# Hybrid block: bidirectional retention and gated convolution, merged, projected and normalised

A Trainium2 kernel in Tile, and a series of changes to it. Each change is traced through the code, then its result is given.

The kernel transposes and RMS-normalises a 512 × 2048 input, multiplies it by slices of `w_in`, builds a rotary retention branch and a gated convolution branch, merges them through `w_branch`, and ends with `w_out`, a residual and a final norm. Every weight slice is an entry of `pieces`; `run` (for a few slices the setup code) loads it and splits it into high and low float32r parts; `run` issues its matmuls with three products per pair, and calls a post function (`out_tile` for `w_out`) on the last slice of a group. After each piece `run` also executes one list from `background`, which is how the retention steps of eight heads are spread among the value and up-projection groups. Intermediate results go through DRAM tiles such as `v_d`, `ret_d` and `conv_d`, and SBUF tiles of one tag share slots, for example three for `T` and one for `h1`, `br0` and `y`. Tile derives the waits from the order in which the code names reads and writes.

## The inputs

The reference program's inputs, by name, type and shape:

~~~text
x: float32 [1, 512, 2048]
norm_gain: float32 [1, 2048]
w_in: float32 [1, 2048, 12288]
decay_logit_fwd: float32 [1, 8]
decay_logit_bwd: float32 [1, 8]
ret_gn_gain: float32 [1, 1024]
conv_w: float32 [1, 3, 1024]
w_branch: float32 [1, 2, 1024, 2048]
w_out: float32 [1, 2048, 2048]
final_gain: float32 [2048]
~~~

## The kernel

This version passes the check below.

~~~python
from contextlib import ExitStack
import numpy as np
import concourse.bass as bass
import concourse.tile as tile
from concourse import mybir
from concourse.masks import make_identity
from concourse._compat import with_exitstack
F32 = mybir.dt.float32
F32R = mybir.dt.float32r
I32 = mybir.dt.int32
AF = mybir.ActivationFunctionType
ALU = mybir.AluOpType
PSUM = bass.MemoryType.PSUM
P = 128
S = 512
D = 2048
H = 8
KT = D // P
NT = S // P
BW = 1024
EPS = 1e-6
TW = S + (NT - 1) * P
OFF = (NT - 1) * P
@with_exitstack
def hybrid_block_kernel(
    ctx: ExitStack,
    tc: tile.TileContext,
    x: bass.AP,
    norm_gain: bass.AP,
    w_in: bass.AP,
    logit_f: bass.AP,
    logit_b: bass.AP,
    gn_gain: bass.AP,
    conv_w: bass.AP,
    w_branch: bass.AP,
    w_out: bass.AP,
    final_gain: bass.AP,
    rope: bass.AP,
    out: bass.AP,
):
    nc = tc.nc
    xs = x[0].rearrange("(t p) d -> t p d", p=P)
    outs = out[0].rearrange("(t p) d -> t p d", p=P)
    const = ctx.enter_context(tc.tile_pool(name="const", bufs=1))
    big = ctx.enter_context(tc.tile_pool(name="big", bufs=1))
    tpp = ctx.enter_context(tc.tile_pool(name="tp", bufs=3, reuse_waits="tile"))
    WF = 7 * 256
    dr = ctx.enter_context(tc.tile_pool(name="dr", bufs=1, space=bass.MemoryType.DRAM))
    psx = ExitStack()
    pools = {"ps": psx.enter_context(tc.tile_pool(name="psA", bufs=2, space=PSUM))}
    def acc_tile():
        return pools["ps"].tile([P, 2, S], F32, name="acc", tag="acc")
    def T():
        return tpp.tile([P, 2, S], F32, name="T", tag="T")
    warm = const.tile([P, 1], F32, name="warm")
    nc.gpsimd.memset(warm, 0.0)
    nc.scalar.activation(warm, warm, AF.Copy)
    NG, GG, CW = KT, BW // P, 3 * BW // P
    NROW = GG + CW
    colp = const.tile([P, NG + NROW], F32, name="colp")
    lg = const.tile([P, 2, H], F32, name="lg")
    XC = D // S
    ssx = const.tile([P, NT, XC], F32, name="ssx")
    gate_d = dr.tile([2, KT, P, S], F32, name="gate_d")
    ret_d = dr.tile([GG, P, S], F32, name="ret_d")
    conv_d = dr.tile([GG, P, S], F32, name="conv_d")
    m1_d = dr.tile([KT, P, S], F32, name="m1_d")
    k_d = dr.tile([H, P, S], F32, name="k_d")
    q_d = dr.tile([H, P, S], F32, name="q_d")
    g_d = dr.tile([H, P, S], F32, name="g_d")
    v_d = dr.tile([H // 2, P, NT * 2 * P], F32, name="v_d")
    a21_d = dr.tile([2, KT // 2, P, 256], F32R, name="a21_d")
    hx = ExitStack()
    rsx = ExitStack()
    rsp = rsx.enter_context(tc.tile_pool(name="rsp", bufs=1, side="right", reuse_waits="tile"))
    rsrow = rsp.tile([P, S], F32, name="rsrow")
    rot = rsp.tile([P, 2, S], F32, name="rot")
    pools["wp"] = hx.enter_context(tc.tile_pool(name="wp", bufs=3, side="right", reuse_waits="tile"))
    RS = -8192.0
    def rsqrt_col(pool, a, y, t):
        nc.vector.tensor_scalar(
            y.bitcast(I32), a.bitcast(I32), -0.5, float(0x5F3759DF), op0=ALU.mult, op1=ALU.add
        )
        s = 1.0
        for _ in range(3):
            nc.vector.scalar_tensor_tensor(t, y, a, y, op0=ALU.mult, op1=ALU.mult)
            nc.vector.scalar_tensor_tensor(y, t, -3.0 * s * s, y, op0=ALU.add, op1=ALU.mult)
            s *= -2.0 * s * s
        assert s == RS
    pieces = []
    fin = {}
    state = {"loaded": 0, "split": 0, "used": 0, "full": False, "banks": 0, "limit": 0}
    def pin(ins):
        if not state["full"]:
            tc.keep_in_program_order(ins)
    def load(pc, lo=0, hi=None):
        a, b = pc["dims"]
        if lo == 0:
            if pc.get("x4"):
                pc["F"] = fin["lr"].tile([P, WF], F32, name="raw", tag="raw4")
            else:
                pc["F"] = pools["wp"].tile([P, pools.get("WF", WF)], F32, name="raw", tag="raw", bufs=3)
            pc["raw"] = pc["F"][:, : a * b].rearrange("p (a b) -> p a b", a=a)
        pin(nc.sync.dma_start(out=pc["raw"][:, lo:hi], in_=pc["src"][:, lo:hi]))
    def split(pc, lo=0, hi=None):
        a, b = pc["dims"]
        if lo == 0:
            fl = []
            for n, k in (("whi", 3), ("wlo", 2)):
                if pc.get("last", 8) < 8 - k:
                    fl.append(fin[n][pc["last"]])
                else:
                    fl.append(pools["wp"].tile([P, pools.get("WF", WF)], F32R, name=n, tag=n, bufs=k))
            if pc.get("forms"):
                sums(pc)
                pc["w"] = fl
                split_to(fl[0], fl[1], pc["F"])
                return
            pc["w"] = [f[:, : a * b].rearrange("p (a b) -> p a b", a=a) for f in fl]
        split_to(pc["w"][0][:, lo:hi], pc["w"][1][:, lo:hi], pc["raw"][:, lo:hi])
    def sums(pc):
        f = pc["F"]
        low = f[:, 0:512].rearrange("p (r c x) -> p r c x", r=2, c=2)
        b12 = f[:, 512:1024].rearrange("p (r c x) -> p r c x", r=2, c=2)[:, :, 1, :]
        s = f[:, 1024:].rearrange("p (f r x) -> p f r x", f=3, r=2)
        b21, b22 = low[:, :, 0, :], low[:, :, 1, :]
        diag = bass.AP(b22.tensor, b22.offset, [b22.ap[0], [256, 2], [384, 2], [1, P]])
        both21 = b21.unsqueeze(2).broadcast_to([P, 2, 2, P])
        nc.vector.tensor_tensor(s[:, 0:2].rearrange("p f r x -> p r f x"), diag, both21, op=ALU.add)
        nc.vector.tensor_tensor(b21, s[:, 1], b22, op=ALU.add)
        nc.vector.tensor_tensor(s[:, 2], b21, b12, op=ALU.add)
    def split_to(hi, lo, src):
        pin(nc.scalar.activation(hi, src, AF.Copy))
        pin(nc.vector.tensor_tensor(lo, src, hi.bitcast(F32), op=ALU.subtract))
    def mm3(acc, l, r, start, stop, **kw):
        (lh, ll), (rh, rl) = l, r
        pin(nc.tensor.matmul(acc, lh, rh, start=start, stop=False, **kw))
        pin(nc.tensor.matmul(acc, lh, rl, start=False, stop=False, **kw))
        pin(nc.tensor.matmul(acc, ll, rh, start=False, stop=stop, **kw))
    background = []
    def split_upto(n):
        while state["split"] < min(n, state["limit"]):
            split(pieces[state["split"]])
            state["split"] += 1
    def run(upto):
        while state["used"] < upto:
            i = state["used"]
            while state["loaded"] < min(i + 4, state["limit"]):
                load(pieces[state["loaded"]])
                state["loaded"] += 1
            split_upto(i + (3 if i >= XC - 1 else 1))
            pieces[i]["use"](pieces[i])
            state["used"] += 1
            if background:
                for f in background.pop(0):
                    f()
    win = w_in[0].rearrange("(k p) c -> p k c", p=P)
    def group(src, nk, rhs, post, mid=None, ahead=None):
        st = {}
        for q in range(nk // 4):
            def use(pc, q=q):
                if q == 0:
                    st["acc"] = acc_tile()
                    if ahead:
                        ahead()
                wh, wl = pc["w"]
                first = bool(mid) and q == 0
                for n in range(8):
                        j, k = (n % 2, n // 2) if first else (n // 4, n % 4)
                        kt = 4 * q + k
                        c = slice(j * P, (j + 1) * P)
                        for t, r in rhs(kt):
                            mm3(
                                st["acc"][:, j, t : t + r.shape[2]],
                                (wh[:, k, c], wl[:, k, c]),
                                (r[:, 0], r[:, 1]),
                                kt == 0,
                                kt == nk - 1,
                                skip_group_check=True,
                            )
                        if n == 1 and mid:
                            mid(q)
                if q == nk // 4 - 1:
                    post(st["acc"])
            pieces.append({"dims": (4, 256), "src": src[:, 4 * q : 4 * q + 4, :], "use": use})
    def group_s(src, post):
        st = {}
        order = [
            (0, 0, "b11", "d4"), (0, 1, "b12", "a11"), (1, 1, "b22", "a12"), (1, 0, "u", "a22"),
            (3, 0, "z", "a7"), (3, 1, "w", "d6"), (2, 0, "v", "a1"),
        ]
        seen = [next(i for i, o in enumerate(order) if o[0] == b) for b in range(4)]
        for q in range(KT // 4):
            def use(pc, q=q):
                if q == 0:
                    tiles = [fin["p4"].tile([P, 2, S], F32, name="acc", tag="acc") for _ in range(2)]
                    st["acc"] = tiles if state["banks"] else tiles[::-1]
                    state["banks"] += 1
                for n, (bank, half, b, a) in enumerate(order):
                    acc = st["acc"][bank // 2][:, bank % 2, half * 256 : half * 256 + 256]
                    for r in range(2):
                        x = token_form(a, q + 4 * r)
                        mm3(
                            acc,
                            [weight_form(w, b, r) for w in pc["w"]],
                            (x[:, 0], x[:, 1]),
                            q == 0 and r == 0 and n in seen,
                            q == KT // 4 - 1 and r == 1,
                            skip_group_check=True,
                        )
                if q == KT // 4 - 1:
                    post(combine(*st["acc"]))
            rows = src.rearrange("p (i q) c -> p i q c", q=4)[:, :, q, :]
            pieces.append({"dims": (4, 256), "src": rows, "use": use, "forms": True})
    def weight_form(w, name, r):
        at = {"v": 0, "b22": 128, "b11": 512, "b12": 640}
        if name in at:
            o = 256 * r + at[name]
        else:
            o = 1024 + 256 * "zuw".index(name) + 128 * r
        return w[:, o : o + 128]
    def token_form(name, j):
        if name in ("a11", "a12", "a22"):
            return h_part(j + 8 * (name[2] == "1"), 256 * (name[1] == "2"))
        i = ("d6", "d4", "a1", "a7").index(name)
        return part["forms"][j % 4][:, :, j // 4, i, :]
    def combine(x, y):
        t = T()
        flat = t.rearrange("p j (i s) -> p (j i) s", i=2)
        halves = lambda v: v.rearrange("p (i s) -> p i s", i=2)
        o = state["banks"] % 2 * 2 * S
        s, d = [halves(fin["sd"][:, o + i * S : o + i * S + S]) for i in range(2)]
        nc.scalar.activation(s, halves(x[:, 0, :]), AF.Copy)
        back = x[:, 1, :]
        back = bass.AP(back.tensor, back.offset + 256, [back.ap[0], [-256, 2], [1, 256]])
        nc.vector.tensor_tensor(flat[:, 1:3, :], s, halves(x[:, 1, :]), op=ALU.add)
        nc.vector.tensor_tensor(d, s, back, op=ALU.subtract)
        m1 = y[:, 0, 0:256].unsqueeze(1).broadcast_to([P, 2, 256])
        nc.vector.tensor_tensor(d, d, m1, op=ALU.add)
        nc.vector.tensor_tensor(flat[:, 0:4:3, :], d, halves(y[:, 1, :]), op=ALU.add)
        return t
    def token_forms(j):
        f4 = T().rearrange("p k (i s) -> p (k i) s", i=2)
        add = lambda o, x: nc.vector.tensor_tensor(o, x[:, 0].bitcast(F32), x[:, 1].bitcast(F32), op=ALU.add)
        for n, (kt, t) in enumerate(((8 + j, 0), (8 + j, 256))):
            add(f4[:, n], h_part(kt, t))
        add(f4[:, 2:4].rearrange("p i s -> p (i s)"), h1[:, :, j, :])
        g = T().rearrange("p k (i s) -> p (k i) s", i=2)
        a21 = f4[:, 1:2, :].broadcast_to([P, 2, 256])
        nc.vector.tensor_tensor(g[:, 0:2, :], a21, f4[:, 0:4:3, :], op=ALU.subtract)
        nc.vector.tensor_tensor(g[:, 2, :], f4[:, 0, :], g[:, 1, :], op=ALU.subtract)
        nc.vector.tensor_tensor(g[:, 3, :], f4[:, 2, :], g[:, 2, :], op=ALU.subtract)
        fm = part["forms"][j % 4]
        split_to(fm[:, 0, j // 4], fm[:, 1, j // 4], g)
    def group_tok(src, post):
        st = {}
        for q in range(KT // 4):
            def use(pc, q=q):
                if q == 0:
                    st["acc"] = acc_tile()
                wh, wl = pc["w"]
                av = st["acc"].rearrange("p b (u c) -> p (b u) c", u=2)
                for t in range(NT):
                    for k in range(4):
                        kt = 4 * q + k
                        c = slice(t % 2 * P, (t % 2 + 1) * P)
                        x = h_part(kt, t // 2 * 256)
                        mm3(
                            av[:, t, :],
                            (x[:, 0, c], x[:, 1, c]),
                            (wh[:, k, :], wl[:, k, :]),
                            kt == 0 and t % 2 == 0,
                            kt == KT - 1,
                            skip_group_check=True,
                        )
                if q == KT // 4 - 1:
                    post(st["acc"])
            pieces.append({"dims": (4, 256), "src": src[:, 4 * q : 4 * q + 4, :], "use": use})
    h1 = big.tile([P, 2, KT // 2, S], F32R, name="h1", tag="h1")
    h00 = big.tile([P, 2, KT // 2, 256], F32R, name="h00", tag="h00")
    hold = {}
    def h_part(kt, t):
        j = kt % 8
        if kt < 8:
            return h1[:, :, j, t : t + 256]
        return hold["h10"](j) if t else h00[:, :, j, :]
    def h_rows(kt):
        if kt < 8:
            return [(0, h1[:, :, kt, :])]
        return [(0, h_part(kt, 0)), (256, h_part(kt, 256))]
    part = {}
    rps = {}
    def tmp(n="tmp"):
        return rps["sb"].tile([P, S], F32, name=n, tag="tmp", bufs=5)
    xst = ExitStack()
    xp = xst.enter_context(tc.tile_pool(name="xp", bufs=2, side="right", reuse_waits="tile"))
    rows = xp.tile([NROW, P], F32, name="rows", bufs=1)
    grow = xp.tile([NG, P], F32, name="grow", bufs=1)
    nc.scalar.dma_start(out=grow, in_=norm_gain[0].rearrange("(a p) -> a p", p=P))
    lraw = xp.tile([P, 2, H], F32, name="lraw", bufs=1)
    ident = xp.tile([P, P], F32, name="ident", bufs=1)
    make_identity(nc, ident)
    onesf = xp.tile([P, P], F32, name="onesf", bufs=1)
    nc.gpsimd.memset(onesf, 1.0 / P)
    xb = [xp.tile([P, 2, NT, S], F32, name=f"xb{i}", tag="xb") for i in range(2)]
    xc = [xb[c // 2][:, c % 2] for c in range(XC)]
    def load_x(c, lo=0, hi=S):
        for t in range(NT):
            pin(nc.sync.dma_start(out=xc[c][:, t, lo:hi], in_=xs[t][:, c * S + lo : c * S + hi]))
    def split_k(k):
        if k % 2:
            split(pieces[0], k - 1, k + 1)
    def transpose_x(c, then=None):
        for k in range(NT):
            kt = c * NT + k
            pt = xps.tile([P, S], F32, name="xtp")
            for t in range(NT):
                pin(nc.tensor.transpose(pt[:, t * P : (t + 1) * P], xc[c][:, t, k * P : (k + 1) * P], ident))
            g = colp[:, kt : kt + 1]
            for t, o in h_rows(kt):
                pin(nc.scalar.activation(o[:, 0], pt[:, t : t + o.shape[2]], AF.Copy, scale=g))
            for t, o in h_rows(kt):
                pin(
                    nc.vector.scalar_tensor_tensor(
                        o[:, 1], pt[:, t : t + o.shape[2]], g, o[:, 0].bitcast(F32), op0=ALU.mult, op1=ALU.subtract
                    )
                )
            if then:
                then(k)
    def square_x(c):
        for t in range(NT):
            junk = xp.tile([P, S], F32, name="junk", tag="junk")
            pin(nc.scalar.activation(junk, xc[c][:, t, :], AF.Square, accum_out=ssx[:, t, c : c + 1]))
    def mid_x(q):
        if q < XC - 1:
            transpose_x(q + 1)
            split_upto(q + 2)
            square_x(q)
    def rms_x():
        a = const.tile([P, NT], F32, name="msx")
        nc.vector.tensor_reduce(a, ssx, axis=mybir.AxisListType.X, op=ALU.add)
        nc.vector.tensor_scalar(a, a, 1.0 / D, EPS, op0=ALU.mult, op1=ALU.add)
        rs = const.tile([P, NT], F32, name="rsx")
        for t in range(NT):
            c = slice(t, t + 1)
            rsqrt_col(const, a[:, c], rs[:, c], ssx[:, t, 0:1])
        nc.vector.tensor_scalar(rs, rs, 1.0 / RS, None, op0=ALU.mult)
        sp = xps.tile([P, S], F32, name="xtp")
        tt = T()
        for t in range(NT):
            b = tt[:, 0, t * P : t * P + P]
            nc.vector.tensor_scalar(b[:, :P], onesf, rs[:, t : t + 1], None, op0=ALU.mult)
            nc.tensor.transpose(sp[:, t * P : (t + 1) * P], b[:, :P], ident)
        nc.vector.tensor_scalar(rsrow, sp, float(P), None, op0=ALU.mult)
        for i in range(2):
            nc.vector.tensor_tensor(rot[:, i, :], rot[:, i, :], rsrow, op=ALU.mult)
        return rs
    def log_decays():
        l16 = lraw.rearrange("p a h -> p (a h)")
        t = T()[:, 0, :]
        u, z, z2, pz, w = [t[:, 16 * i : 16 * i + 16] for i in range(5)]
        nc.vector.tensor_scalar(u, l16, -1.0, None, op0=ALU.mult)
        nc.vector.tensor_tensor(u, u, l16, op=ALU.min)
        nc.scalar.activation(u, u, AF.Exp)
        nc.vector.tensor_scalar(w, u, 2.0, None, op0=ALU.add)
        nc.vector.reciprocal(w, w)
        nc.vector.tensor_tensor(z, u, w, op=ALU.mult)
        nc.vector.tensor_tensor(z2, z, z, op=ALU.mult)
        nc.vector.tensor_scalar(pz, z2, 1.0 / 19, None, op0=ALU.mult)
        for k in range(8, 0, -1):
            nc.vector.scalar_tensor_tensor(pz, pz, 1.0 / (2 * k + 1), z2, op0=ALU.add, op1=ALU.mult)
        nc.vector.scalar_tensor_tensor(pz, pz, 1.0, z, op0=ALU.add, op1=ALU.mult)
        nc.vector.tensor_scalar(w, l16, 0.0, None, op0=ALU.min)
        nc.vector.scalar_tensor_tensor(
            lg.rearrange("p a h -> p (a h)"), pz, -2.0, w, op0=ALU.mult, op1=ALU.add
        )
        nc.vector.tensor_scalar(lg[:, 1, :], lg[:, 1, :], -1.0, None, op0=ALU.mult)
    brs = {}
    heads = {}
    def both(row):
        return row.unsqueeze(1).broadcast_to([P, 2, S])
    def pair(d, i):
        return d[2 * i : 2 * i + 2].rearrange("d p s -> p d s")
    def rotary_post(d, i):
        def post(acc):
            if "rs" not in rps:
                rps["rs"] = rms_x()
            sw = T()
            r = T() if acc.tensor.name.startswith("acc") else acc
            nc.scalar.activation(sw[0:64], acc[64:128], AF.Copy)
            nc.scalar.activation(sw[64:128], acc[0:64], AF.Copy)
            nc.vector.tensor_tensor(r, acc, both(rot[:, 0, :]), op=ALU.mult)
            nc.vector.tensor_tensor(sw, sw, both(rot[:, 1, :]), op=ALU.mult)
            nc.vector.tensor_tensor(r, r, sw, op=ALU.add)
            nc.gpsimd.dma_start(out=pair(d, i), in_=r)
        return post
    def v_post(i):
        def post(acc):
            v = T().rearrange("p a b -> p (a b)")
            av = acc.rearrange("p b (u c) -> p (b u) c", u=2)
            for t in range(NT):
                nc.scalar.activation(v[:, t * 256 : t * 256 + 256], av[:, t, :], AF.Copy, scale=rps["rs"][:, t : t + 1])
            nc.gpsimd.dma_start(out=v_d[i], in_=v)
        return post
    def g_post(i):
        def post(t):
            nc.vector.tensor_tensor(t, t, both(rsrow), op=ALU.mult)
            sg = T()
            nc.scalar.activation(sg, t, AF.Sigmoid)
            for j in range(2):
                c = colp[:, NG + 2 * i + j : NG + 2 * i + j + 1]
                nc.vector.scalar_tensor_tensor(sg[:, j], t[:, j], c, sg[:, j], op0=ALU.mult, op1=ALU.mult)
            nc.gpsimd.dma_start(out=pair(g_d, i), in_=sg)
        return post
    SCALE = float(np.float32(P) ** np.float32(-0.5))
    def decay_table(h):
        tb = rps["sb"].tile([P, TW], F32, name="tb", bufs=1)
        dist = rps["dist"]
        nc.vector.tensor_scalar(tb, dist, lg[:, 1, h : h + 1], None, op0=ALU.mult)
        nc.vector.scalar_tensor_tensor(tb, dist, lg[:, 0, h : h + 1], tb, op0=ALU.mult, op1=ALU.min)
        nc.scalar.activation(tb, tb, AF.Exp)
        heads[h]["tb"] = tb
    def score(h, m):
        hd = heads[h]
        (qh, ql), (kh, kl) = hd["q"], hd["k"]
        sp = rps["p"].tile([P, S], F32, name="sp", tag="sp")
        c = slice(m * P, (m + 1) * P)
        mm3(sp, (kh[:, c], kl[:, c]), (qh, ql), True, True)
        s = tmp()
        o0 = OFF - m * P
        nc.vector.scalar_tensor_tensor(s, sp, SCALE, hd["tb"][:, o0 : o0 + S], op0=ALU.mult, op1=ALU.mult)
        sh = rps["sb"].tile([P, S], F32R, name="sh", bufs=5)
        sl = rps["sb"].tile([P, S], F32R, name="sl", bufs=5)
        split_to(sh, sl, s)
        hd["s", m] = (sh, sl)
    def outp(h, m):
        hd = heads[h]
        if m == 0:
            hd["o"] = rps["p"].tile([P, S], F32, name="op", tag="op")
        vh, vl = hd["v"]
        mm3(hd["o"], (vh[:, m, h % 2, :], vl[:, m, h % 2, :]), hd["s", m], m == 0, m == NT - 1)
    def square(h):
        hd = heads[h]
        sq = tmp()
        nc.scalar.activation(sq, hd["o"], AF.Square)
        sh = rps["sb"].tile([P, S], F32R, name="sh", bufs=5)
        sl = rps["sb"].tile([P, S], F32R, name="sl", bufs=5)
        nc.vector.tensor_copy(sh, sq)
        nc.vector.tensor_tensor(sl, sq, sh.bitcast(F32), op=ALU.subtract)
        hd["sq"] = (sh, sl)
    def rms_o(h):
        hd = heads[h]
        sh, sl = hd["sq"]
        mp = rps["p"].tile([P, S], F32, name="sp", tag="sp")
        ones = rps["ones"]
        nc.tensor.matmul(mp, ones, sh, start=True, stop=False)
        nc.tensor.matmul(mp, ones, sl, start=False, stop=True)
        a = tmp()
        nc.vector.tensor_scalar(a, mp, EPS, None, op0=ALU.add)
        y = tmp()
        nc.scalar.activation(y, a, AF.Ln)
        nc.scalar.activation(y, y, AF.Exp, scale=-0.5)
        hd["a"], hd["y"] = a, y
    def finish(h):
        hd = heads[h]
        a, y = hd["a"], hd["y"]
        t = tmp()
        nc.vector.scalar_tensor_tensor(t, y, -0.5, y, op0=ALU.mult, op1=ALU.mult)
        nc.vector.tensor_tensor(t, t, a, op=ALU.mult)
        nc.vector.scalar_tensor_tensor(y, t, 1.5, y, op0=ALU.add, op1=ALU.mult)
        nc.vector.tensor_tensor(y, hd["o"], y, op=ALU.mult)
        nc.vector.tensor_tensor(y, y, hd["g"], op=ALU.mult)
        if h < 4:
            nc.gpsimd.dma_start(out=ret_d[h], in_=y)
        else:
            split_to(rps["br0"][:, 0, h], rps["br0"][:, 1, h], y)
    def fetch(i):
        v = T()
        nc.gpsimd.dma_start(out=v.rearrange("p a b -> p (a b)"), in_=v_d[i])
        heads[2 * i, "v"] = v
    def split_v(i):
        sb = rps["sb"]
        v = heads[2 * i, "v"].rearrange("p a (t e) -> p (a t) e", t=4)
        hi = sb.tile([P, NT, 2, P], F32R, name="vh", bufs=1)
        lo = sb.tile([P, NT, 2, P], F32R, name="vl", bufs=1)
        split_to(hi.rearrange("p t j e -> p (t j) e"), lo.rearrange("p t j e -> p (t j) e"), v)
        for h in (2 * i, 2 * i + 1):
            heads.setdefault(h, {})["v"] = (hi, lo)
    def fetch_head(h):
        hd = heads.setdefault(h, {})
        for n, d in (("k", k_d), ("q", q_d)):
            hd[n + "f"] = rps["sb"].tile([P, S], F32, name="st", tag="st", bufs=2)
            nc.gpsimd.dma_start(out=hd[n + "f"], in_=d[h])
    def split_head(h):
        hd = heads[h]
        for n in ("k", "q"):
            hi = rps["sb"].tile([P, S], F32R, name=n + "h", bufs=1)
            lo = rps["sb"].tile([P, S], F32R, name=n + "l", bufs=1)
            split_to(hi, lo, hd[n + "f"])
            hd[n] = (hi, lo)
    def fetch_g(h):
        heads[h]["g"] = rps["sb"].tile([P, S], F32, name="g", tag="g", bufs=1)
        nc.gpsimd.dma_start(out=heads[h]["g"], in_=g_d[h])
    def open_branch():
        br0 = rps["br0"] = big.tile([P, 2, GG, S], F32R, name="br0", tag="h1")
        brs[0] = lambda kt: [(0, br0[:, :, kt, :])]
        for i in range(2):
            load_branch(0, i)
    def retention_program():
        L = lambda f, *v: (lambda: f(*v))
        steps = [[] for _ in range(3 * H + 5)]
        for h in range(H):
            i = h // 2
            own = [
                [L(split_head, h), L(decay_table, h)] + ([L(fetch_head, h + 1)] if h + 1 < H else []),
                [L(score, h, 0), L(score, h, 1)],
                [L(score, h, 2), L(score, h, 3), L(fetch_g, h)],
                [L(outp, h, 0), L(outp, h, 1)],
                [L(outp, h, 2), L(outp, h, 3), L(square, h)],
                [],
                [L(rms_o, h)],
                [L(finish, h)],
            ]
            if h % 2 == 0:
                own[1].insert(0, L(split_v, i))
            elif h + 1 < H:
                own[1].append(L(fetch, i + 1))
            for k, s in enumerate(own):
                steps[3 * h + k] = s + steps[3 * h + k] if k == 3 else steps[3 * h + k] + s
        steps[17].insert(0, open_branch)
        return steps
    hTf = h_rows
    def cols(base, i):
        return win[:, :, base + 256 * i : base + 256 * i + 256]
    for i in range(4):
        kp = rotary_post(k_d, i)
        if i == 0:
            kl = lambda acc, kp=kp: background.extend([[], [lambda: kp(acc)]])
            group(cols(BW, i), KT, hTf, kl, mid_x)
        else:
            group(cols(BW, i), KT, hTf, kp)
    group_tok(cols(2 * BW, 0), v_post(0))
    n_a = len(pieces)
    wb = [w_branch[0, n].rearrange("(k p) c -> p k c", p=P) for n in range(2)]
    def gate_post(i):
        n, d = i // 8, i % 8
        def post(t):
            nc.vector.tensor_tensor(t, t, both(rsrow), op=ALU.mult)
            nc.scalar.activation(t, t, AF.Sigmoid)
            nc.gpsimd.dma_start(out=pair(gate_d[n], d), in_=t)
        return post
    cs = {}
    def conv_posts(i):
        def cc_post(t):
            cs["u"] = t
        def cx_post(t):
            u = cs["u"]
            nc.vector.tensor_tensor(u, u, t, op=ALU.mult)
            rs2 = T()[:, 0, :]
            nc.vector.tensor_tensor(rs2, rsrow, rsrow, op=ALU.mult)
            nc.vector.tensor_tensor(u, u, both(rs2), op=ALU.mult)
            y = cs["y"] = t
            for j in range(2):
                col = [colp[:, NG + GG + k * GG + 2 * i + j : NG + GG + k * GG + 2 * i + j + 1] for k in range(3)]
                nc.scalar.activation(y[:, j, :], u[:, j, :], AF.Copy, scale=col[1])
                nc.vector.scalar_tensor_tensor(
                    y[:, j, 1:S], u[:, j, 0 : S - 1], col[0], y[:, j, 1:S], op0=ALU.mult, op1=ALU.add
                )
                nc.vector.scalar_tensor_tensor(
                    y[:, j, 0 : S - 1], u[:, j, 1:S], col[2], y[:, j, 0 : S - 1], op0=ALU.mult, op1=ALU.add
                )
        def cb_post(t):
            y = cs["y"]
            nc.vector.tensor_tensor(t, t, y, op=ALU.mult)
            nc.vector.tensor_tensor(t, t, both(rsrow), op=ALU.mult)
            cs["y"] = t
        def cg_post(t):
            nc.vector.tensor_tensor(t, t, both(rsrow), op=ALU.mult)
            y = cs["y"]
            nc.vector.tensor_tensor(y, t, y, op=ALU.mult)
            nc.scalar.activation(t, t, AF.Sigmoid)
            nc.vector.tensor_tensor(t, t, y, op=ALU.mult)
            nc.gpsimd.dma_start(out=conv_d[2 * i : 2 * i + 2].rearrange("d p s -> p d s"), in_=t)
        return ((1, cc_post), (2, cx_post), (0, cb_post), (3, cg_post))
    others = [(cols(0, i), rotary_post(q_d, i)) for i in range(4)] + [(cols(3 * BW, i), g_post(i)) for i in range(4)]
    others += [(cols(8 * BW, i), gate_post(i)) for i in list(range(8, 16)) + list(range(8))]
    for i in range(BW // 256):
        for n, (off, post) in enumerate(conv_posts(i)):
            group_s(cols((4 + off) * BW, i), post)
            for _ in range((1, 2, 1, 2)[n]):
                group_s(*others.pop(0))
    assert not others
    n_s = len(pieces)
    for i in range(n_a + 4, n_s, 4):
        pieces[i]["x4"] = True
    mT = []
    ms = {}
    def load_gate(i):
        g = T()
        nc.gpsimd.dma_start(out=g, in_=pair(gate_d[1], i))
        ms["g", i] = g
    def conv_up_post(i):
        def post(acc):
            t = ms["g", i]
            nc.vector.tensor_tensor(t, acc, t, op=ALU.mult)
            nc.gpsimd.dma_start(out=pair(m1_d, i), in_=t)
        return post
    def slot(n, i):
        return rps["stg"][:, n, i % 2]
    def load_merge(i):
        nc.gpsimd.dma_start(out=slot(0, i), in_=pair(gate_d[0], i))
        nc.gpsimd.dma_start(out=slot(1, i), in_=pair(m1_d, i))
    def ret_up_post(i):
        def post(acc):
            t = slot(0, i)
            nc.vector.tensor_tensor(t, acc, t, op=ALU.mult)
            nc.vector.tensor_tensor(t, t, slot(1, i), op=ALU.add)
            k = slice(2 * i, 2 * i + 2)
            split_to(mT[0][:, k, :], mT[1][:, k, :], t)
            if i + 2 < D // 256:
                load_merge(i + 2)
        return post
    def up_group(n, i, post):
        c = slice(i * 256, (i + 1) * 256)
        if n == 1:
            ahead = lambda: load_gate(i)
            group(wb[n][:, :, c], BW // P, lambda kt: brs[n](kt), post, ahead=ahead)
        else:
            group(wb[n][:, :, c], BW // P, lambda kt: brs[n](kt), post)
    group_tok(cols(2 * BW, 1), v_post(1))
    for i in range(2):
        up_group(1, i, conv_up_post(i))
        group_tok(cols(2 * BW, i + 2), v_post(i + 2))
    for i in range(2, 8):
        up_group(1, i, conv_up_post(i))
    n_r = len(pieces)
    for i in range(D // 256):
        up_group(0, i, ret_up_post(i))
    n_up = len(pieces)
    def load_branch(n, i):
        d = (ret_d, conv_d)[n]
        t = T()
        nc.gpsimd.dma_start(out=t, in_=pair(d, i))
        k = slice(2 * i, 2 * i + 2)
        hi, lo = (bt[i][:, 0], bt[i][:, 1]) if n else (rps["br0"][:, 0, k, :], rps["br0"][:, 1, k, :])
        split_to(hi, lo, t)
    wo = w_out[0].rearrange("(k p) c -> p k c", p=P)
    NE = D // S
    def out_tile(e, t, acc, c0=0, w=S):
        c = slice(e * S + c0, e * S + c0 + w)
        y = fin["y"][t]
        nc.vector.tensor_tensor(y[:, c], acc, y[:, c], op=ALU.add)
        i = e + (c0 > 0)
        junk = fin["pool"].tile([P, S], F32, name="junk", tag="junk", bufs=1)
        nc.scalar.activation(junk[:, :w], y[:, c], AF.Square, accum_out=fin["ss"][:, t, i : i + 1])
        a = fin["a"][:, t : t + 1]
        if c.stop < D:
            nc.vector.tensor_scalar(a, fin["ss"][:, t, i : i + 1], 1.0 / D, EPS if i == 0 else a, op0=ALU.mult, op1=ALU.add)
            nc.gpsimd.tensor_tensor(y[:, c], y[:, c], fin["g"][:, c], op=ALU.mult)
            return
        nc.vector.tensor_scalar(a, fin["ss"][:, t, i : i + 1], 1.0 / D, a, op0=ALU.mult, op1=ALU.add)
        rs = fin["rs"][:, t : t + 1]
        rsqrt_col(fin["pool"], a, rs, fin["t"][:, t : t + 1])
        def put(lo, hi):
            nc.sync.dma_start(out=outs[t][:, lo:hi], in_=y[:, lo:hi])
        k = [0, 384, 768, 1280, D]
        nc.scalar.activation(y[:, k[0] : k[1]], y[:, k[0] : k[1]], AF.Copy, scale=rs)
        put(k[0], k[1])
        nc.vector.tensor_scalar(y[:, k[2] : k[3]], y[:, k[2] : k[3]], rs, None, op0=ALU.mult)
        put(k[2], k[3])
        nc.scalar.activation(y[:, k[1] : k[2]], y[:, k[1] : k[2]], AF.Copy, scale=rs)
        put(k[1], k[2])
        nc.vector.scalar_tensor_tensor(y[:, c], y[:, c], rs, fin["g"][:, c], op0=ALU.mult, op1=ALU.mult)
        nc.vector.tensor_scalar(y[:, k[3] : c.start], y[:, k[3] : c.start], rs, None, op0=ALU.mult)
        put(k[3], k[4])
    def out_group(e):
        st, cut = {}, []
        last = e == NE - 1
        for q in range(KT // 2):
            def use(pc, q=q):
                if q == 0 and not last:
                    pool = fin["ps2"] if e % 2 == 0 else pools["ps"]
                    st["acc"] = [pool.tile([P, 2, S], F32, name="acc", tag="acc") for _ in range(2)]
                st[q] = pc["w"]
                if not last:
                    for t in range(NT):
                        for k in range(2):
                            kt = 2 * q + k
                            c = slice(t * P, (t + 1) * P)
                            mm3(
                                st["acc"][t // 2][:, t % 2, :],
                                (mT[0][:, kt, c], mT[1][:, kt, c]),
                                (pc["w"][0][:, k, :], pc["w"][1][:, k, :]),
                                kt == 0,
                                kt == KT - 1,
                            )
                    if q == KT // 2 - 1:
                        for t in range(NT):
                            out_tile(e, t, st["acc"][t // 2][:, t % 2, :])
                elif q == KT // 2 - 1:
                    for t in range(NT):
                        c = slice(t * P, (t + 1) * P)
                        w = S if t < NT - 1 else S // 2
                        for b in range(S // w):
                            acc = acc_tile()
                            f = slice(b * w, (b + 1) * w)
                            for kt in range(KT):
                                wh, wl = st[kt // 2]
                                mm3(
                                    acc[:, 0, :w],
                                    (mT[0][:, kt, c], mT[1][:, kt, c]),
                                    (wh[:, kt % 2, f], wl[:, kt % 2, f]),
                                    kt == 0,
                                    kt == KT - 1,
                                )
                            out_tile(e, t, acc[:, 0, :w], b * w, w)
            pc = {"dims": (2, S), "src": wo[:, 2 * q : 2 * q + 2, e * S : (e + 1) * S], "use": use}
            if last:
                pc["last"] = q
            cut.append(pc)
        return cut
    NX = 5
    cuts = [out_group(e) for e in range(NE)]
    for e in range(NE - 1):
        for q, pc in enumerate(cuts[e]):
            pieces.append(pc)
            if e == NE - 2 and 1 <= q <= NX:
                pieces.append(cuts[-1][q - 1])
    pieces.extend(cuts[-1][NX:])
    state["limit"] = n_s
    h10x = ExitStack()
    h10p = h10x.enter_context(tc.tile_pool(name="h10", bufs=1, reuse_waits="tile"))
    h10 = h10p.tile([P, 2, KT // 2, 256], F32R, name="h10")
    hold["h10"] = lambda j: h10[:, :, j, :]
    load_x(0, 0, S // 2)
    load(pieces[0], 0, 2)
    load_x(0, S // 2, S)
    load(pieces[0], 2, 4)
    state["loaded"] = 1
    ps_x = tc.tile_pool(name="xps", bufs=4, space=PSUM)
    xps = ps_x.__enter__()
    for _ in range(3):
        cp = xps.tile([P, S], F32, name="xtp")
        for t in range(NT):
            pin(nc.tensor.transpose(cp[:, t * P : (t + 1) * P], ident, ident))
    cp = xps.tile([P, S], F32, name="xtp")
    pin(nc.tensor.transpose(cp[:, :NG], grow, ident[:NG, :NG]))
    pin(nc.vector.tensor_copy(colp[:, :NG], cp[:, :NG]))
    for c in range(1, XC):
        load_x(c)
        if c < XC - 1:
            load(pieces[c])
            state["loaded"] += 1
    transpose_x(0, split_k)
    state["split"] = 1
    pin(nc.sync.dma_start(out=rot, in_=rope.rearrange("a p s -> p a s")))
    for i, src in enumerate((logit_f, logit_b)):
        pin(nc.sync.dma_start(out=lraw[:, i, :], in_=src[0:1, :].broadcast_to([P, H])))
    pin(nc.sync.dma_start(out=rows[0:GG, :], in_=gn_gain[0].rearrange("(a p) -> a p", p=P)))
    pin(nc.sync.dma_start(out=rows[GG:, :], in_=conv_w[0].rearrange("j (a p) -> (j a) p", p=P)))
    run(XC - 1)
    split_upto(XC + 1)
    square_x(XC - 1)
    run(XC)
    state["full"] = True
    run(XC + 1)
    cp = xps.tile([P, S], F32, name="xtp")
    nc.tensor.transpose(cp[:, :NROW], rows, ident[:NROW, :NROW])
    nc.vector.tensor_copy(colp[:, NG:], cp[:, :NROW])
    log_decays()
    ps_x.__exit__(None, None, None)
    xst.close()
    for z in range(2):
        nc.gpsimd.dma_start(out=a21_d[z].rearrange("j p s -> p j s"), in_=h10[:, z])
    fms = ExitStack()
    fm = [
        fms.enter_context(tc.tile_pool(name=f"fm{i}", bufs=1, side="right", reuse_waits="tile")).tile(
            [P, 2, 2, 4, 256], F32R, name="fm"
        )
        for i in (3, 2, 1, 0)
    ]
    part["forms"] = fm[::-1]
    for j in (0, 4, 1, 5, 2, 6, 3, 7):
        background.extend([[lambda j=j: token_forms(j)], []])
    run(n_a)
    while background:
        for f in background.pop(0):
            f()
    psx.close()
    h10x.close()
    with tc.tile_pool(name="p4", bufs=4, space=PSUM) as p4:
        fin["p4"] = p4
        lr = ctx.enter_context(tc.tile_pool(name="lr", bufs=1, reuse_waits="tile"))
        fin["lr"] = lr
        fin["sd"] = lr.tile([P, 2 * WF], F32, name="sd", tag="ev")
        run(n_s)
    fms.close()
    hx.close()
    pools["ps"] = ctx.enter_context(tc.tile_pool(name="psR", bufs=2, space=PSUM))
    pools["wp"] = ctx.enter_context(tc.tile_pool(name="wpR", bufs=3, reuse_waits="tile"))
    pools["WF"] = 1024
    bbx = ExitStack()
    bb = bbx.enter_context(tc.tile_pool(name="bb", bufs=1, reuse_waits="tile"))
    bt = [bb.tile([P, 2, 2, S], F32R, name=f"b{i}") for i in range(4)]
    brs[1] = lambda kt: [(0, bt[kt // 2][:, :, kt % 2, :])]
    state["limit"] = len(pieces)
    for _ in range(3):
        load(pieces[state["loaded"]])
        state["loaded"] += 1
    split_upto(n_s + 2)
    rsx.close()
    ha = lr.tile([P, 2, 7, 256], F32R, name="h10", tag="ev")
    hb = lr.tile([P, WF], F32R, name="h10b", tag="raw4")
    hb = hb[:, :512].rearrange("p (z j s) -> p z j s", z=2, j=1)
    hold["h10"] = lambda j: hb[:, :, 0] if j == 7 else ha[:, :, j]
    for z in range(2):
        nc.gpsimd.dma_start(out=ha[:, z], in_=a21_d[z, 0:7].rearrange("j p s -> p j s"))
        nc.gpsimd.dma_start(out=hb[:, z], in_=a21_d[z, 7:8].rearrange("j p s -> p j s"))
    ret = ExitStack()
    rps["sb"] = ret.enter_context(tc.tile_pool(name="ret", bufs=2, side="right", reuse_waits="tile"))
    rps["p"] = ret.enter_context(tc.tile_pool(name="rps", bufs=2, space=PSUM))
    dist = rps["dist"] = rps["sb"].tile([P, TW], F32, name="dist", bufs=1)
    ones = rps["ones"] = rps["sb"].tile([P, P], F32R, name="ones", bufs=1)
    onesf = rps["sb"].tile([P, P], F32, name="onesf", bufs=1)
    nc.gpsimd.memset(onesf, 1.0 / P)
    nc.vector.tensor_copy(ones, onesf)
    nc.gpsimd.iota(dist, pattern=[[1, TW]], base=-OFF, channel_multiplier=-1, allow_small_or_imprecise_dtypes=True)
    fetch(0)
    fetch_head(0)
    steps = retention_program()
    for f in steps.pop(0):
        f()
    for i in range(4):
        steps[i // 2].append(lambda i=i: load_branch(1, i))
    background.extend(steps)
    run(n_r - 2)
    rps["stg"] = big.tile([P, 2, 2, 2, S], F32, name="stg", tag="h00")
    for i in range(2):
        load_merge(i)
    run(n_r)
    while background:
        for f in background.pop(0):
            f()
    ret.close()
    bbx.close()
    mp = ctx.enter_context(tc.tile_pool(name="mp", bufs=1, side="right", reuse_waits="tile"))
    mTb = mp.tile([P, 2, KT, S], F32R, name="mT")
    mT.extend([mTb[:, 0], mTb[:, 1]])
    run(n_up)
    fp = ctx.enter_context(tc.tile_pool(name="fin", bufs=1, reuse_waits="tile"))
    fin["pool"] = fp
    fin["ps2"] = ctx.enter_context(tc.tile_pool(name="ps2", bufs=2, space=PSUM))
    y = big.tile([P, NT, D], F32, name="y", tag="h1")
    fin["y"] = [y[:, t] for t in range(NT)]
    fin["g"] = big.tile([P, D], F32, name="fgain", tag="h00")
    wx = lr.tile([P, 2 * WF], F32R, name="whi", tag="ev")
    wy = lr.tile([P, WF], F32R, name="whi3", tag="raw4")
    fin["whi"] = [wx[:, 1024 * i : 1024 * i + 1024] for i in range(3)] + [wy[:, :1024]] + [fp.tile([P, 1024], F32R, name="whi4")]
    fin["wlo"] = [tpp.tile([P, 1024], F32R, name="wlo", tag="T") for _ in range(3)]
    fin["wlo"] += [fp.tile([P, 1024], F32R, name=f"wlo{i}") for i in range(3)]
    fin["ss"] = fp.tile([P, NT, NE + 1], F32, name="fss")
    for n in ("a", "rs", "t"):
        fin[n] = fp.tile([P, NT], F32, name=f"f{n}")
    nc.gpsimd.dma_start(out=fin["g"], in_=final_gain.partition_broadcast(P))
    nc.gpsimd.tensor_scalar(fin["g"], fin["g"], 1.0 / RS, None, op0=ALU.mult)
    for t in range(NT):
        nc.gpsimd.dma_start(out=fin["y"][t], in_=xs[t])
    run(len(pieces))
_INS = [
    "x", "norm_gain", "w_in", "decay_logit_fwd", "decay_logit_bwd", "ret_gn_gain",
    "conv_w", "w_branch", "w_out", "final_gain",
]
_OUTS = [((1, 512, 2048), "float32")]
def _rope():
    inv = np.float32(10000.0) ** (-np.arange(0, P, 2, dtype=np.float32) / np.float32(P))
    ang = inv[:, None] * np.arange(S, dtype=np.float32)[None, :]
    c, s = np.cos(ang), np.sin(ang)
    return np.stack([np.concatenate([c, c]), np.concatenate([-s, s])]).astype(np.float32)
def kernel(**inputs):
    import concourse.bacc as _bacc
    import concourse.tile as _tile
    from concourse import mybir as _mybir
    from concourse.bass_utils import run_bass_kernel_spmd as _run
    nc = _bacc.Bacc("TRN2", target_bir_lowering=False, num_devices=1)
    given = [np.ascontiguousarray(inputs[n]) for n in _INS] + [_rope()]
    arrays, args = {}, []
    for name, a in zip(_INS + ["rope"], given):
        arrays[f"in_{name}_dram"] = a
        args.append(nc.dram_tensor(f"in_{name}_dram", a.shape, _mybir.dt.from_np(a.dtype), kind="ExternalInput").ap())
    for i, (shape, dtype) in enumerate(_OUTS):
        dt = _mybir.dt.from_np(np.dtype(dtype))
        args.append(nc.dram_tensor(f"out_{i}_dram", shape, dt, kind="ExternalOutput").ap())
    with _tile.TileContext(nc) as tc:
        hybrid_block_kernel(tc, *args)
    r = _run(nc, [arrays], core_ids=[0])
    got = tuple(r.results[0][f"out_{i}_dram"] for i in range(len(_OUTS)))
    return got[0]
~~~

## The check

Each version is built for the chip and then run in the instruction-level simulator with its race detector on. The run must end, and the outputs must be finite and agree with the reference within bounds. A version can fail by a data race (a PSUM bank conflict among them), a semaphore race, a deadlock, NaN or inf, wrong values, a read of memory that it has not written, or a refusal by the build. The simulator fills memory that was never written with NaN and refuses most reads of bytes that still belong to an earlier tile. Tile gives a tile its slot at its first write; tiles of one tag take their slots in the order in which the code first writes them, while other ready work may be reordered; a deadlock over slots is found when the kernel is built.

## Change 1, to the kernel above

~~~diff
--- before.py
+++ after.py
@@ -429,8 +429,8 @@
         s = tmp()
         o0 = OFF - m * P
         nc.vector.scalar_tensor_tensor(s, sp, SCALE, hd["tb"][:, o0 : o0 + S], op0=ALU.mult, op1=ALU.mult)
-        sh = rps["sb"].tile([P, S], F32R, name="sh", bufs=5)
-        sl = rps["sb"].tile([P, S], F32R, name="sl", bufs=5)
+        sh = rps["sb"].tile([P, S], F32R, name="sh", bufs=3)
+        sl = rps["sb"].tile([P, S], F32R, name="sl", bufs=3)
         split_to(sh, sl, s)
         hd["s", m] = (sh, sl)
     def outp(h, m):
@@ -443,8 +443,8 @@
         hd = heads[h]
         sq = tmp()
         nc.scalar.activation(sq, hd["o"], AF.Square)
-        sh = rps["sb"].tile([P, S], F32R, name="sh", bufs=5)
-        sl = rps["sb"].tile([P, S], F32R, name="sl", bufs=5)
+        sh = rps["sb"].tile([P, S], F32R, name="sh", bufs=3)
+        sl = rps["sb"].tile([P, S], F32R, name="sl", bufs=3)
         nc.vector.tensor_copy(sh, sq)
         nc.vector.tensor_tensor(sl, sq, sh.bitcast(F32), op=ALU.subtract)
         hd["sq"] = (sh, sl)
@@ -470,10 +470,7 @@
         nc.vector.scalar_tensor_tensor(y, t, 1.5, y, op0=ALU.add, op1=ALU.mult)
         nc.vector.tensor_tensor(y, hd["o"], y, op=ALU.mult)
         nc.vector.tensor_tensor(y, y, hd["g"], op=ALU.mult)
-        if h < 4:
-            nc.gpsimd.dma_start(out=ret_d[h], in_=y)
-        else:
-            split_to(rps["br0"][:, 0, h], rps["br0"][:, 1, h], y)
+        nc.gpsimd.dma_start(out=ret_d[h], in_=y)
     def fetch(i):
         v = T()
         nc.gpsimd.dma_start(out=v.rearrange("p a b -> p (a b)"), in_=v_d[i])
~~~

The change cuts the `sh` and `sl` tiles from five slots to three and makes `finish` send every head's result to `ret_d`. Two things are to be checked: whether three slots let `score`, `outp`, `square` and `rms_o` proceed without a circular wait, and whether every head slice of `br0` is written before the `up_group(0, ...)` matmuls read it.

Three scores fill the three `sh` and `sl` slots, and `score(h, 3)` needs a fourth pair. `outp(h, 0)` reads `hd["s", 0]` and the values and writes an `op` tile, nothing of m = 3, and `pin` imposes no order because `state["full"]` is True. It therefore frees a pair. After `square(h)`, one pair is held and the next head's first two scores take the others; `outp(h + 1, 0)` frees one in the second `op` slot. No circle closes.

`br0` has eight head slices. `open_branch` runs `load_branch(0, i)` for i in `range(2)`, which writes slices 0:2 and 2:4 from `ret_d`. Heads 4–7 were written by the deleted `split_to(rps["br0"][:, 0, h], ...)`; now `finish` puts them in `ret_d[4]` to `ret_d[7]` only.

`up_group(0, 0, ...)` reads `br0[:, :, kt, :]` for kt 0–3 in its first piece and kt 4–7 in its second. `br0` carries `tag="h1"` in the one-buffer pool `big`, so the bytes at kt = 4 still belong to `h1`. That read is illegal, and a chip would multiply leftover activations.

Verdict: it reads memory that it has not written, or goes out of bounds.

Result: the version read memory that it had not written, or went out of bounds.

~~~text
RuntimeError: Attempt to read data for sbuf tensor br0_11486 (id: 893) accessed memory that's potentially conflicting with
  - h1_92 (line 279, id: 12)
~~~

## Change 2, to the kernel above

~~~diff
--- before.py
+++ after.py
@@ -429,8 +429,8 @@
         s = tmp()
         o0 = OFF - m * P
         nc.vector.scalar_tensor_tensor(s, sp, SCALE, hd["tb"][:, o0 : o0 + S], op0=ALU.mult, op1=ALU.mult)
-        sh = rps["sb"].tile([P, S], F32R, name="sh", bufs=5)
-        sl = rps["sb"].tile([P, S], F32R, name="sl", bufs=5)
+        sh = rps["sb"].tile([P, S], F32R, name="sh", bufs=3)
+        sl = rps["sb"].tile([P, S], F32R, name="sl", bufs=3)
         split_to(sh, sl, s)
         hd["s", m] = (sh, sl)
     def outp(h, m):
@@ -443,8 +443,8 @@
         hd = heads[h]
         sq = tmp()
         nc.scalar.activation(sq, hd["o"], AF.Square)
-        sh = rps["sb"].tile([P, S], F32R, name="sh", bufs=5)
-        sl = rps["sb"].tile([P, S], F32R, name="sl", bufs=5)
+        sh = rps["sb"].tile([P, S], F32R, name="sh", bufs=3)
+        sl = rps["sb"].tile([P, S], F32R, name="sl", bufs=3)
         nc.vector.tensor_copy(sh, sq)
         nc.vector.tensor_tensor(sl, sq, sh.bitcast(F32), op=ALU.subtract)
         hd["sq"] = (sh, sl)
~~~

The change cuts the `sh` and `sl` tiles in `score` and `square` from five slots to three. Two things are to be checked: whether the fourth `score` of a head can get its slots through an `outp` that does not depend on it, and whether the pair held from `square` to `rms_o` leaves the next head's scores slots that are released in time.

A head issues `score(h, 0)` to `score(h, 3)` before `outp(h, 0)`, and three pairs fill the slots. The fourth pair is first written in `split_to`, after its product has moved from `sp` into a `tmp` tile. `outp(h, 0)` reads `hd["s", 0]`, `vh` and `vl` and writes its `op` tile, none of them made by `score(h, 3)`. `state["full"]` is True, so `pin` adds no order; `outp(h, 0)` can run ahead, and its third matmul releases the pair that the fourth score takes.

`square(h)` needs the finished `hd["o"]`, so all four score pairs have been read when it takes one. Scores 0 and 1 of head h + 1 take the other two. Head h holds one of two `op` slots until `finish(h)`; head h + 1 uses the other, so `outp(h + 1, 0)` and `outp(h + 1, 1)` free pairs for scores 2 and 3.

The matmuls of `rms_o(h)` need only the square pair, `ones` and an `sp` slot. Waiting scores hold two of five `tmp` tiles and no `sp`, so that pair is released too.

Verdict: it passes the check.

Result: the version passed the check.

## Change 3, on top of change 2

~~~diff
--- before.py
+++ after.py
@@ -55,6 +55,8 @@
     warm = const.tile([P, 1], F32, name="warm")
     nc.gpsimd.memset(warm, 0.0)
     nc.scalar.activation(warm, warm, AF.Copy)
+    ident = const.tile([P, P], F32, name="ident")
+    make_identity(nc, ident)
     NG, GG, CW = KT, BW // P, 3 * BW // P
     NROW = GG + CW
     colp = const.tile([P, NG + NROW], F32, name="colp")
@@ -74,6 +76,7 @@
     rsx = ExitStack()
     rsp = rsx.enter_context(tc.tile_pool(name="rsp", bufs=1, side="right", reuse_waits="tile"))
     rsrow = rsp.tile([P, S], F32, name="rsrow")
+    rs2row = rsp.tile([P, S], F32, name="rs2row")
     rot = rsp.tile([P, 2, S], F32, name="rot")
     pools["wp"] = hx.enter_context(tc.tile_pool(name="wp", bufs=3, side="right", reuse_waits="tile"))
     RS = -8192.0
@@ -138,6 +141,7 @@
         pin(nc.tensor.matmul(acc, lh, rl, start=False, stop=False, **kw))
         pin(nc.tensor.matmul(acc, ll, rh, start=False, stop=stop, **kw))
     background = []
+    later = []
     def split_upto(n):
         while state["split"] < min(n, state["limit"]):
             split(pieces[state["split"]])
@@ -151,6 +155,10 @@
             split_upto(i + (3 if i >= XC - 1 else 1))
             pieces[i]["use"](pieces[i])
             state["used"] += 1
+            for x in later:
+                x[0] -= 1
+            while later and later[0][0] < 0:
+                later.pop(0)[1]()
             if background:
                 for f in background.pop(0):
                     f()
@@ -494,8 +502,8 @@
     def split_head(h):
         hd = heads[h]
         for n in ("k", "q"):
-            hi = rps["sb"].tile([P, S], F32R, name=n + "h", bufs=1)
-            lo = rps["sb"].tile([P, S], F32R, name=n + "l", bufs=1)
+            hi = rps["sb"].tile([P, S], F32R, name=n + "h")
+            lo = rps["sb"].tile([P, S], F32R, name=n + "l")
             split_to(hi, lo, hd[n + "f"])
             hd[n] = (hi, lo)
     def fetch_g(h):
@@ -508,27 +516,25 @@
             load_branch(0, i)
     def retention_program():
         L = lambda f, *v: (lambda: f(*v))
-        steps = [[] for _ in range(3 * H + 5)]
-        for h in range(H):
-            i = h // 2
+        steps = [[] for _ in range(6 * (H // 2) + 3)]
+        for i in range(H // 2):
+            a, b = 2 * i, 2 * i + 1
             own = [
-                [L(split_head, h), L(decay_table, h)] + ([L(fetch_head, h + 1)] if h + 1 < H else []),
-                [L(score, h, 0), L(score, h, 1)],
-                [L(score, h, 2), L(score, h, 3), L(fetch_g, h)],
-                [L(outp, h, 0), L(outp, h, 1)],
-                [L(outp, h, 2), L(outp, h, 3), L(square, h)],
-                [],
-                [L(rms_o, h)],
-                [L(finish, h)],
+                [L(split_v, i), L(split_head, a), L(decay_table, a), L(fetch_head, b)],
+                [L(score, a, 0), L(score, a, 1)],
+                [L(outp, a, 0), L(outp, a, 1), L(score, a, 2), L(score, a, 3), L(fetch_g, a)],
+                [L(outp, a, 2), L(outp, a, 3), L(square, a), L(split_head, b), L(decay_table, b)],
+                [L(score, b, 0), L(score, b, 1), L(rms_o, a)] + ([L(fetch, i + 1), L(fetch_head, a + 2)] if b + 1 < H else []),
+                [L(outp, b, 0), L(outp, b, 1), L(score, b, 2), L(score, b, 3), L(finish, a), L(fetch_g, b)],
+                [L(outp, b, 2), L(outp, b, 3), L(square, b)],
+                [L(rms_o, b)],
+                [L(finish, b)],
             ]
-            if h % 2 == 0:
-                own[1].insert(0, L(split_v, i))
-            elif h + 1 < H:
-                own[1].append(L(fetch, i + 1))
             for k, s in enumerate(own):
-                steps[3 * h + k] = s + steps[3 * h + k] if k == 3 else steps[3 * h + k] + s
-        steps[17].insert(0, open_branch)
-        return steps
+                steps[6 * i + k] += s
+        steps[16].insert(0, open_branch)
+        n = 21
+        return [[]] + [sum(steps[k * len(steps) // n : (k + 1) * len(steps) // n], []) for k in range(n)]
     hTf = h_rows
     def cols(base, i):
         return win[:, :, base + 256 * i : base + 256 * i + 256]
@@ -539,7 +545,8 @@
             group(cols(BW, i), KT, hTf, kl, mid_x)
         else:
             group(cols(BW, i), KT, hTf, kp)
-    group_tok(cols(2 * BW, 0), v_post(0))
+    for i in range(2):
+        group_tok(cols(2 * BW, i), v_post(i))
     n_a = len(pieces)
     wb = [w_branch[0, n].rearrange("(k p) c -> p k c", p=P) for n in range(2)]
     def gate_post(i):
@@ -627,11 +634,12 @@
             group(wb[n][:, :, c], BW // P, lambda kt: brs[n](kt), post, ahead=ahead)
         else:
             group(wb[n][:, :, c], BW // P, lambda kt: brs[n](kt), post)
-    group_tok(cols(2 * BW, 1), v_post(1))
-    for i in range(2):
+    for n in range(2):
+        up_group(1, n, conv_up_post(n))
+    for i in range(2, 4):
+        group_tok(cols(2 * BW, i), v_post(i))
         up_group(1, i, conv_up_post(i))
-        group_tok(cols(2 * BW, i + 2), v_post(i + 2))
-    for i in range(2, 8):
+    for i in range(4, 8):
         up_group(1, i, conv_up_post(i))
     n_r = len(pieces)
     for i in range(D // 256):
@@ -780,7 +788,7 @@
         for i in (3, 2, 1, 0)
     ]
     part["forms"] = fm[::-1]
-    for j in (0, 4, 1, 5, 2, 6, 3, 7):
+    for j in range(KT // 2):
         background.extend([[lambda j=j: token_forms(j)], []])
     run(n_a)
     while background:
@@ -807,7 +815,11 @@
     for _ in range(3):
         load(pieces[state["loaded"]])
         state["loaded"] += 1
+    for i in range(4):
+        load_branch(1, i)
     split_upto(n_s + 2)
+    while later:
+        later.pop(0)[1]()
     rsx.close()
     ha = lr.tile([P, 2, 7, 256], F32R, name="h10", tag="ev")
     hb = lr.tile([P, WF], F32R, name="h10b", tag="raw4")
@@ -827,20 +839,15 @@
     nc.gpsimd.iota(dist, pattern=[[1, TW]], base=-OFF, channel_multiplier=-1, allow_small_or_imprecise_dtypes=True)
     fetch(0)
     fetch_head(0)
-    steps = retention_program()
-    for f in steps.pop(0):
-        f()
-    for i in range(4):
-        steps[i // 2].append(lambda i=i: load_branch(1, i))
-    background.extend(steps)
+    background.extend(retention_program())
     run(n_r - 2)
+    while background:
+        for f in background.pop(0):
+            f()
     rps["stg"] = big.tile([P, 2, 2, 2, S], F32, name="stg", tag="h00")
     for i in range(2):
         load_merge(i)
     run(n_r)
-    while background:
-        for f in background.pop(0):
-            f()
     ret.close()
     bbx.close()
     mp = ctx.enter_context(tc.tile_pool(name="mp", bufs=1, side="right", reuse_waits="tile"))
~~~

The change reschedules retention by head pairs, moves a value group and the `load_branch(1, i)` calls earlier, double-buffers the split keys and queries, and adds `ident` and `rs2row` tiles. Two things are to be checked: whether SBUF holds the added tiles beside the `fm`, `wp` and `lr` pools, and whether each `fetch(i)` follows the `v_post(i)` that writes `v_d[i]`.

When `lr` opens, `psx` and `h10x` are closed, but `const`, `big`, `tp`, `rsp`, `wp` and the four `fm` pools are open. Per partition, `big` takes 32 KiB for tag `h1` and 16 KiB for `h00`; `tp` takes 3 × 4 = 12 KiB. `wp` has eight slots of 1792 floats, 8 × 7 = 56 KiB, and the `fm` tiles take 4 × 16 = 64 KiB. `rsp` held 2 KiB of `rsrow` and 4 KiB of `rot`; `rs2row` makes it 8 KiB. `ident` adds 0.5 KiB to `const`.

That is 188.5 KiB before the small `const` tiles. The Trainium skill's page "SBUF — State Buffer" gives about 208 KiB usable, which leaves at most 19.5 KiB. `lr` needs 7 KiB for `raw4` and 2 × 7 KiB for `ev`, 21 KiB together. The pool cannot be placed.

The second place holds: past `n_s`, `fetch(2)` follows piece 9 and `v_post(2)` is in piece 7; `fetch(3)` follows piece 14 and `v_post(3)` is in piece 13. Posts 0 and 1 precede `n_a`. The layout of SBUF alone stops the build.

Verdict: the build refuses it.

Result: the version was refused by the build.

~~~text
ValueError: Not enough space for pool "lr" with 21 kb per partition, max_allocated=0 in MemoryType.SB. There was 18.9375 kb per partition left
  Pool allocated at kernel.py:801
  line 901, in kernel: hybrid_block_kernel(tc, *args)
~~~

## Change 4, on top of change 2

~~~diff
--- before.py
+++ after.py
@@ -138,6 +138,7 @@
         pin(nc.tensor.matmul(acc, lh, rl, start=False, stop=False, **kw))
         pin(nc.tensor.matmul(acc, ll, rh, start=False, stop=stop, **kw))
     background = []
+    later = []
     def split_upto(n):
         while state["split"] < min(n, state["limit"]):
             split(pieces[state["split"]])
@@ -151,6 +152,10 @@
             split_upto(i + (3 if i >= XC - 1 else 1))
             pieces[i]["use"](pieces[i])
             state["used"] += 1
+            for x in later:
+                x[0] -= 1
+            while later and later[0][0] < 0:
+                later.pop(0)[1]()
             if background:
                 for f in background.pop(0):
                     f()
@@ -470,10 +475,7 @@
         nc.vector.scalar_tensor_tensor(y, t, 1.5, y, op0=ALU.add, op1=ALU.mult)
         nc.vector.tensor_tensor(y, hd["o"], y, op=ALU.mult)
         nc.vector.tensor_tensor(y, y, hd["g"], op=ALU.mult)
-        if h < 4:
-            nc.gpsimd.dma_start(out=ret_d[h], in_=y)
-        else:
-            split_to(rps["br0"][:, 0, h], rps["br0"][:, 1, h], y)
+        nc.gpsimd.dma_start(out=ret_d[h], in_=y)
     def fetch(i):
         v = T()
         nc.gpsimd.dma_start(out=v.rearrange("p a b -> p (a b)"), in_=v_d[i])
@@ -489,13 +491,13 @@
     def fetch_head(h):
         hd = heads.setdefault(h, {})
         for n, d in (("k", k_d), ("q", q_d)):
-            hd[n + "f"] = rps["sb"].tile([P, S], F32, name="st", tag="st", bufs=2)
+            hd[n + "f"] = rps["sb"].tile([P, S], F32, name="st", tag="st", bufs=3)
             nc.gpsimd.dma_start(out=hd[n + "f"], in_=d[h])
     def split_head(h):
         hd = heads[h]
         for n in ("k", "q"):
-            hi = rps["sb"].tile([P, S], F32R, name=n + "h", bufs=1)
-            lo = rps["sb"].tile([P, S], F32R, name=n + "l", bufs=1)
+            hi = rps["sb"].tile([P, S], F32R, name=n + "h")
+            lo = rps["sb"].tile([P, S], F32R, name=n + "l")
             split_to(hi, lo, hd[n + "f"])
             hd[n] = (hi, lo)
     def fetch_g(h):
@@ -508,27 +510,25 @@
             load_branch(0, i)
     def retention_program():
         L = lambda f, *v: (lambda: f(*v))
-        steps = [[] for _ in range(3 * H + 5)]
-        for h in range(H):
-            i = h // 2
+        steps = [[] for _ in range(6 * (H // 2) + 3)]
+        for i in range(H // 2):
+            a, b = 2 * i, 2 * i + 1
             own = [
-                [L(split_head, h), L(decay_table, h)] + ([L(fetch_head, h + 1)] if h + 1 < H else []),
-                [L(score, h, 0), L(score, h, 1)],
-                [L(score, h, 2), L(score, h, 3), L(fetch_g, h)],
-                [L(outp, h, 0), L(outp, h, 1)],
-                [L(outp, h, 2), L(outp, h, 3), L(square, h)],
-                [],
-                [L(rms_o, h)],
-                [L(finish, h)],
+                [L(split_v, i), L(split_head, a), L(decay_table, a), L(fetch_head, b)],
+                [L(score, a, 0), L(score, a, 1)],
+                [L(outp, a, 0), L(outp, a, 1), L(score, a, 2), L(score, a, 3), L(fetch_g, a)],
+                [L(outp, a, 2), L(outp, a, 3), L(square, a), L(split_head, b), L(decay_table, b)],
+                [L(score, b, 0), L(score, b, 1), L(rms_o, a)] + ([L(fetch, i + 1), L(fetch_head, a + 2)] if b + 1 < H else []),
+                [L(outp, b, 0), L(outp, b, 1), L(score, b, 2), L(score, b, 3), L(finish, a), L(fetch_g, b)],
+                [L(outp, b, 2), L(outp, b, 3), L(square, b)],
+                [L(rms_o, b)],
+                [L(finish, b)],
             ]
-            if h % 2 == 0:
-                own[1].insert(0, L(split_v, i))
-            elif h + 1 < H:
-                own[1].append(L(fetch, i + 1))
             for k, s in enumerate(own):
-                steps[3 * h + k] = s + steps[3 * h + k] if k == 3 else steps[3 * h + k] + s
-        steps[17].insert(0, open_branch)
-        return steps
+                steps[6 * i + k] += s
+        steps[16].insert(0, open_branch)
+        n = 21
+        return [[]] + [sum(steps[k * len(steps) // n : (k + 1) * len(steps) // n], []) for k in range(n)]
     hTf = h_rows
     def cols(base, i):
         return win[:, :, base + 256 * i : base + 256 * i + 256]
@@ -539,7 +539,8 @@
             group(cols(BW, i), KT, hTf, kl, mid_x)
         else:
             group(cols(BW, i), KT, hTf, kp)
-    group_tok(cols(2 * BW, 0), v_post(0))
+    for i in range(2):
+        group_tok(cols(2 * BW, i), v_post(i))
     n_a = len(pieces)
     wb = [w_branch[0, n].rearrange("(k p) c -> p k c", p=P) for n in range(2)]
     def gate_post(i):
@@ -627,11 +628,12 @@
             group(wb[n][:, :, c], BW // P, lambda kt: brs[n](kt), post, ahead=ahead)
         else:
             group(wb[n][:, :, c], BW // P, lambda kt: brs[n](kt), post)
-    group_tok(cols(2 * BW, 1), v_post(1))
-    for i in range(2):
+    for n in range(2):
+        up_group(1, n, conv_up_post(n))
+    for i in range(2, 4):
+        group_tok(cols(2 * BW, i), v_post(i))
         up_group(1, i, conv_up_post(i))
-        group_tok(cols(2 * BW, i + 2), v_post(i + 2))
-    for i in range(2, 8):
+    for i in range(4, 8):
         up_group(1, i, conv_up_post(i))
     n_r = len(pieces)
     for i in range(D // 256):
@@ -780,7 +782,7 @@
         for i in (3, 2, 1, 0)
     ]
     part["forms"] = fm[::-1]
-    for j in (0, 4, 1, 5, 2, 6, 3, 7):
+    for j in range(KT // 2):
         background.extend([[lambda j=j: token_forms(j)], []])
     run(n_a)
     while background:
@@ -807,7 +809,11 @@
     for _ in range(3):
         load(pieces[state["loaded"]])
         state["loaded"] += 1
+    for i in range(4):
+        load_branch(1, i)
     split_upto(n_s + 2)
+    while later:
+        later.pop(0)[1]()
     rsx.close()
     ha = lr.tile([P, 2, 7, 256], F32R, name="h10", tag="ev")
     hb = lr.tile([P, WF], F32R, name="h10b", tag="raw4")
@@ -827,20 +833,15 @@
     nc.gpsimd.iota(dist, pattern=[[1, TW]], base=-OFF, channel_multiplier=-1, allow_small_or_imprecise_dtypes=True)
     fetch(0)
     fetch_head(0)
-    steps = retention_program()
-    for f in steps.pop(0):
-        f()
-    for i in range(4):
-        steps[i // 2].append(lambda i=i: load_branch(1, i))
-    background.extend(steps)
+    background.extend(retention_program())
     run(n_r - 2)
+    while background:
+        for f in background.pop(0):
+            f()
     rps["stg"] = big.tile([P, 2, 2, 2, S], F32, name="stg", tag="h00")
     for i in range(2):
         load_merge(i)
     run(n_r)
-    while background:
-        for f in background.pop(0):
-            f()
     ret.close()
     bbx.close()
     mp = ctx.enter_context(tc.tile_pool(name="mp", bufs=1, side="right", reuse_waits="tile"))
~~~

The change reschedules retention by head pairs, moves a value group and the `load_branch(1, i)` calls earlier, adds `st`, key and query slots, and makes `finish` store every head to `ret_d`. Two things are to be checked: whether the enlarged `ret` pool fits in SBUF beside `bb`, `wpR` and `lr`, and whether all eight head slices of `br0` are written before `up_group(0, ...)` reads them.

In the retention phase `big` takes 48 KiB per partition, `tp` 12, `lr` 21, `wpR` 8 × 4 = 32 and `bb` 4 × 8 = 32, together 145. In `ret`, `dist` and `tb` take 7 KiB, the two ones tiles 1, `tmp` 10, `sh` and `sl` 12, `vh` and `vl` 8, `st` 6, the doubled key and query tiles 16 and `g` 2, together 62. With under half a KiB of `const`, 207 KiB fits in the roughly 208 KiB that the Trainium skill's page "SBUF — State Buffer" calls usable.

`br0` is created in `open_branch`, now at the head of `steps[16]`. It calls `load_branch(0, i)` for i in `range(2)`, which fills heads 0–3 from `ret_d`; `finish(3)`, at step 14, has stored the last of these. Heads 4–7 now end in `ret_d[h]`, and the `split_to` that put them into `br0` is deleted.

The second piece of `up_group(0, 0, ...)` reads `br0[:, :, kt, :]` for kt 4–7. `br0` reuses the single slot of `tag="h1"`, so these bytes are still those of `h1`. The read is refused; on a chip old activations would enter the sum.

Verdict: it reads memory that it has not written, or goes out of bounds.

Result: the version read memory that it had not written, or went out of bounds.

~~~text
RuntimeError: Attempt to read data for sbuf tensor br0_11525 (id: 891) accessed memory that's potentially conflicting with
  - h1_92 (line 284, id: 12)
~~~
